# A change to a kernel

A Trainium2 kernel in Tile. Each change is traced through the code before it is run; then its result is given, and at the end why.

## The inputs

From the reference program:

~~~python
D_MODEL = 1024
BATCH = 1
SEQ = 1024
DEPTH = 2
DN_HEADS = 8
DN_DK = 64
DN_DV = 64
DN_CONV = 5
DN_CHUNK = 64
ATTN_HEADS = 8
ATTN_KV_HEADS = 2
ATTN_GROUP = ATTN_HEADS // ATTN_KV_HEADS
ATTN_HD = 64
WINDOW = 128
ATTN_BLOCK = 128
ATTN_SPAN = ATTN_BLOCK + 2 * WINDOW
D_FF = 4 * D_MODEL
NORM_EPS = 1e-6
DN_QK = DN_HEADS * DN_DK
DN_V = DN_HEADS * DN_DV
DN_CONV_CH = 2 * DN_QK + DN_V
ATTN_Q = ATTN_HEADS * ATTN_HD
ATTN_KV = ATTN_KV_HEADS * ATTN_HD
IN_SPLITS = (DN_QK, DN_QK, DN_V, DN_V, 4 * DN_HEADS, ATTN_Q, ATTN_KV, ATTN_KV, 2 * D_MODEL)
IN_COLS = 2 * DN_QK + 2 * DN_V + 4 * DN_HEADS + ATTN_Q + 2 * ATTN_KV + 2 * D_MODEL
kernel_name = "hybrid_gdn_swa_bidir_encoder"
_first_inputs = setup_inputs
_narrow_inputs = setup_inputs
~~~

The reference program's inputs, by name, type and shape:

~~~text
x: float32 [1, 1024, 1024]
w_in: float32 [2, 1024, 4896]
conv_w: float32 [2, 5, 1536]
a_log: float32 [2, 2, 8]
dt_bias: float32 [2, 2, 8]
dn_norm_w: float32 [2, 64]
attn_sink: float32 [2, 8]
w_up_a: float32 [2, 512, 1024]
w_up_b: float32 [2, 512, 1024]
w_out: float32 [2, 1024, 1024]
norm_mix_pre: float32 [2, 1024]
norm_mix_post: float32 [2, 1024]
norm_mlp_pre: float32 [2, 1024]
norm_mlp_post: float32 [2, 1024]
w_mlp_in: float32 [2, 1024, 4096]
w_mlp_out: float32 [2, 4096, 1024]
~~~

## The kernel

This version passes the check below. Parts that the changes do not touch are left out, as marked.

~~~python
import numpy as np
from contextlib import ExitStack
import concourse.bass as bass
import concourse.tile as tile
from concourse import mybir
from concourse._compat import with_exitstack
F32 = mybir.dt.float32
F32R = mybir.dt.float32r
BF16 = mybir.dt.bfloat16
AF = mybir.ActivationFunctionType
ALU = mybir.AluOpType
AX = mybir.AxisListType.X
PSUM = bass.MemoryType.PSUM
P = 128
S = 1024
D = 1024
NT = S // P
DEPTH = 2
NH = 8
NPAIR = 4
DFF = 4096
EPS = 1e-6
NEG = -1.0e4
MASKED = -1.0e30
LA_SLOTS = (4, 4, 2, 2)
LOAD_AT = (0, 2, 4)
PREP_AT = (0, 1, 3, 5)
ZIP_AT = ((1, 2, 5, 6), (2, 5, 8, 9), (7, 8, 11, 12), (7, 11, 13, 14))
ATT_EACH = 8
FILL = ((1, 4), 0, 1, 1, 2, 1, 1)
# ... lines 31 to 34 left out
DVE_LO = ("zA00", "zB00", "ub0", "ub1", "ub2", "ub3", "ua0", "ua1", "ua2", "ua3")
C4_BUFS = 5
SC_BUFS = 9
EARLY = 3
TURN_AT = (1, 3, 5, 7)
C_DQ, C_DK, C_DV, C_DZ, C_GT, C_AQ, C_AK, C_AV, C_GA, C_GB = (
# ... lines 41 to 44 left out
    same = (m // 64) == (j // 64)
# ... lines 46 to 68 left out
def trunk(ctx, tc, x, w_in, conv_w, a_log, dt_bias, dn_norm_w, attn_sink, w_up_a, w_up_b, w_out,
# ... lines 70 to 72 left out
    V, A, G, T, SY = nc.vector, nc.scalar, nc.gpsimd, nc.tensor, nc.sync
    pool = lambda name, bufs=1, **k: tc.tile_pool(name=name, bufs=bufs, reuse_waits="tile", **k)
    cst = ctx.enter_context(tc.tile_pool(name="cst", bufs=1))
    actp = ctx.enter_context(tc.tile_pool(name="actp", bufs=1, side="right"))
    psm = ctx.enter_context(tc.tile_pool(name="psm", bufs=2, space=PSUM))
    psx = ctx.enter_context(tc.tile_pool(name="psx", bufs=2, space=PSUM))
    ax_n = [0]
    def block(i, shape, dt, name):
        return actp.tile(shape, dt, tag=f"act{i}", name=name)
    def act_tile(i, name):
        return block(i, [P, 2, 8, 512], F32R, name)
    def act_form(i, name):
        return block(i, [P, 2, 2, 4, 512], F32R, name)
    mm_n, mm_tags = [0], ["m", "m", "d"]
    def ps_mm(name, tag=None):
        if tag is None:
            tag = mm_tags[mm_n[0] % len(mm_tags)]
            mm_n[0] += 1
        return psm.tile([P, 512], F32, tag=tag, bufs=1 if tag == "d" else 2, name=name)
    def ps_ax(name, tag=None):
        if tag is None:
            tag = ("a", "b", "a", "b", "c")[ax_n[0] % 5]
            ax_n[0] += 1
        return psx.tile([P, 512], F32, tag=tag, bufs=1 if tag == "c" else 2, name=name)
    ident = cst.tile([P, P], F32, name="ident")
    SY.dma_start(ident, c_ident)
    mhalf = cst.tile([P, 16], F32, name="mhalf")
    V.memset(mhalf, -0.5)
    cw = cst.tile([P, 12, 2 * 5], F32, name="cw")
    nsink = cst.tile([P, 2, NH], F32, name="nsink")
    dnw = cst.tile([P, 2, 64], F32, name="dnw")
    dtb = cst.tile([P, 2, 16], F32, name="dtb")
    rate = cst.tile([P, 2, 16], F32, name="rate")
    def params(SY):
        SY.dma_start(nsink, attn_sink.partition_broadcast(P))
        SY.dma_start(dnw, dn_norm_w.partition_broadcast(P))
        SY.dma_start(dtb, dt_bias.rearrange("l d h -> l (d h)").partition_broadcast(P))
        SY.dma_start(rate, a_log.rearrange("l d h -> l (d h)").partition_broadcast(P))
        V.tensor_scalar(nsink, nsink, -1.0, None, ALU.mult)
        V.tensor_scalar(dnw, dnw, 0.5, None, ALU.mult)
        A.activation(rate, rate, AF.Exp)
    class InOrder:
        def __init__(self, eng):
            self.eng, self.last = eng, None
        def __getattr__(self, op):
            def issue(*a, **k):
                ins = getattr(self.eng, op)(*a, **k)
                if self.last is not None:
                    tc.add_manual_dep(ins.ins, self.last.ins.name, mybir.DependencyInfo(
                        mybir.DependencyClass.NoSync, mybir.DependencyReason.DATA), reason="in order")
                self.last = ins
                return ins
            return issue
    def split(dst_hi, dst_lo, src, scale=None):
        if scale is None:
            A.copy(dst_hi, src)
            V.tensor_tensor(dst_lo, src, dst_hi, ALU.subtract)
        else:
            A.activation(dst_hi, src, AF.Copy, scale=scale)
            V.scalar_tensor_tensor(dst_lo, src, scale, dst_hi, ALU.mult, ALU.subtract)
    wu_n = [0]
    def weight_unit(wp, own, src, kk, n, name):
# ... lines 135 to 137 left out
        pw, bw = (wmain, 3) if i % (3 + own) < 3 else (wp, own)
        st = ps_.tile([P, 1024], F32, tag="st", bufs=bs, name="st_" + name)
        SY.dma_start(st[:, :kk * n].rearrange("p (k n) -> p k n", n=n), src)
        w = pw.tile([P, 2, 1024], F32R, tag="whl", bufs=bw, name="w_" + name)
        A.copy(w[:, 0, :kk * n], st[:, :kk * n])
        V.tensor_tensor(w[:, 1, :kk * n], st[:, :kk * n], w[:, 0, :kk * n], ALU.subtract)
        hi = w[:, 0, :kk * n].rearrange("p (k n) -> p k n", n=n)
        lo = w[:, 1, :kk * n].rearrange("p (k n) -> p k n", n=n)
        return hi, lo
    def mm3(o, lh, ll, rh, rl, first, last, eng=T, joins=False):
        eng.matmul(o, lhsT=lh, rhs=rh, start=first, stop=False, skip_group_check=joins)
        eng.matmul(o, lhsT=lh, rhs=rl, start=False, stop=False, skip_group_check=joins)
        eng.matmul(o, lhsT=ll, rhs=rh, start=False, stop=last, skip_group_check=joins)
    def rstd_of(pl, ss, n, inv, tagp, engines=(V, G)):
        ms = pl.tile([P, n], F32, tag=tagp + "ms", bufs=2, name=tagp + "ms")
        engines[0].tensor_scalar(ms, ss, inv, EPS, ALU.mult, ALU.add)
        r = pl.tile([P, n], F32, tag=tagp + "rs", bufs=2, name=tagp + "rs")
        engines[1].tensor_tensor(r, ms, mhalf[:, :n], ALU.pow)
        return r
    def norm_to_T(*a):
        normed_rows(*a)(T)
    def normed_rows(pl, xt, wrow, halves, t, xn, jk, bank=None):
        ss = pl.tile([P, 1], F32, tag="nss", bufs=2, name="nss")
        A.activation(jk, xt, AF.Square, accum_out=ss)
# ... lines 162 to 166 left out
        def turned(eng):
            for q in range(2):
                ps = ps_ax("ps_nT", bank)
                for k in range(4):
                    eng.transpose(ps[:, k * P:(k + 1) * P], xn[:, q, k * P:(k + 1) * P], ident)
                pv = ps.rearrange("p (k n) -> p k n", n=P)
                split(dst[:, 0, 4 * q:4 * q + 4, c0:c0 + P], dst[:, 1, 4 * q:4 * q + 4, c0:c0 + P], pv)
        return turned
    def wrow_tile(pl, src, name):
        w = pl.tile([P, D], F32, tag="wrow", bufs=2, name=name)
        SY.dma_start(w, src.partition_broadcast(P))
        return w
    class Units:
# ... lines 180 to 202 left out
        def want(self, name, loads, width):
            self.index[name] = len(self.specs)
            self.specs.append((loads, width, name))
        def trace(self, eng=SY):
            loads, width, name = self.specs[len(self.live)]
            st = wmain.tile([P, 1024], F32, tag="st", bufs=2, name="st_" + name)
            for o, n, src in loads:
                eng.dma_start(st[:, :width].rearrange("p (k n) -> p k n", n=n[0])[:, :, o:o + n[1]], src)
            w = wmain.tile([P, 2, 1024], F32R, tag="whl", bufs=3, name="w_" + name)
            if name in DVE_LO or (self.l > 0 and len(self.live) < 6):
                split(w[:, 0, :width], w[:, 1, :width], st[:, :width])
            else:
                A.copy(w[:, 0, :width], st[:, :width])
                G.tensor_tensor(w[:, 1, :width], st[:, :width], w[:, 0, :width], ALU.subtract)
            self.live.append(w)
        def ahead(self, n):
            while len(self.live) < min(len(self.specs), n):
                self.trace()
        def unit(self, name):
            self.ahead(self.index[name] + 3)
            return self.live[self.index[name]]
    wmain = ctx.enter_context(pool("W"))
    ahead_units, turns, marks = None, [], []
    hT = [act_tile(0, "hT0"), act_tile(1, "hT1")]
    x_src = x[0]
    for l in range(depth):
# ... lines 229 to 232 left out
        GR = [dr([2, NT, NH, P], f"GR{k}") for k in range(2)]
# ... lines 234 to 241 left out
        units = ahead_units or Units(l)
# ... lines 243 to 245 left out
        with ExitStack() as whole:
            unit, convs, queries, gates = units.unit, units.convs, units.queries, units.gates
            def win_unit(name):
                w = unit(name)
                return w[:, 0].rearrange("p (k n) -> p k n", n=P), w[:, 1].rearrange("p (k n) -> p k n", n=P)
            def formA(hi, lo, hf, name):
                ps = ps_mm(name)
                for k in range(8):
                    mm3(ps, hi[:, k, :], lo[:, k, :], hT[hf][:, 0, k, :], hT[hf][:, 1, k, :], k == 0, k == 7)
                return ps
            with pool(f"P1_{l}") as p1, ExitStack() as outer, ExitStack() as inner:
                pa = inner.enter_context(pool(f"PA_{l}"))
                Vs = pa.tile([P, NT, 2, 2, 64], F32R, name="Vs")
                dec = p1.tile([P, 2, NPAIR, NT], F32, name="dec")
                gsb = p1.tile([P, NT, 32], F32, name="gsb")
                Ct = p1.tile([P, 2, 2, NPAIR, NT, 2], F32, name="Ct")
                KDt = p1.tile([P, 2, NPAIR, NT, 2], F32, name="KDt")
# ... lines 263 to 282 left out
                wz = pa.tile([P, 512], F32, tag="sc2", bufs=1, name="wz")
                def z_out(ps, n, c0, t):
                    if (t, c0) == (0, 0):
                        V.tensor_copy(wz.rearrange("p (h c) -> p h c", c=64),
                                      dnw[:, l].unsqueeze(1).to_broadcast([P, NH, 64]))
                    zt = pa.tile([P, 512], F32, tag="c4", bufs=C4_BUFS, name="zt")
                    A.activation(zt[:, :n], ps[:, :n], AF.Tanh, scale=0.5)
                    V.scalar_tensor_tensor(zt[:, :n], zt[:, :n], 1.0, ps[:, :n], ALU.add, ALU.mult)
                    V.tensor_tensor(zt[:, :n], zt[:, :n], wz[:, c0:c0 + n], ALU.mult)
                    SY.dma_start(Zd[t * P:(t + 1) * P, c0:c0 + n], zt[:, :n])
                Tz = InOrder(T)
                zs_done = [0]
                def turn_at(n):
                    if l > 0 and n in TURN_AT:
                        turns.pop(0)(Tz)
                normed = [0 if l == 0 else NT]
                def need_tile(t):
                    while normed[0] <= min(t, NT - 1):
                        u = normed[0]
                        normed[0] += 1
                        xn = pa.tile([P, D], F32, tag="c4", bufs=C4_BUFS, name="xn")
                        norm_to_T(pa, xs[:, u], w0, hT, u, xn.rearrange("p (q n) -> p q n", q=2), xn)
                if l == 0:
                    w0 = pa.tile([P, S + 4], F32, tag="pad", bufs=2, name="w0")[:, 0:D]
                    xs = block(2, [P, NT, D], F32, "xs")
                    for o in ORDER0:
                        if o == "w":
                            SYo.dma_start(w0, norm_mix_pre[0].partition_broadcast(P))
                        elif o == "z":
                            units.trace(SYo)
                        elif o == "p":
                            params(SYo)
                        else:
                            SYo.dma_start(xs[:, int(o)], x[0, int(o) * P:(int(o) + 1) * P, :])
                def among(i):
                    return tc.high_priority(tc.cur_priority - marks[i]) if l > 0 and i < len(marks) else ExitStack()
                for hf in range(2):
                    zA = formB("zA", hf)
# ... lines 321 to 324 left out
                    for t, ps in formB("zB", hf):
                        z_out(ps, 176, 336, t)
                        A.copy(gsb[:, t, :], ps[:, 176:208])
                        pv = ps[:, 208:336].rearrange("p (a d) -> p a d", d=64)
                        split(Vs[:, t, :, 0, :], Vs[:, t, :, 1, :], pv)
                ctr = block(2, [P, 8192], F32R, f"ctr_{l}")
                Qk = ctr[:, 0:4096].rearrange("p (g s) -> p g s", g=4)
                Kk = [ctr[:, 4096 + 2048 * kv:6144 + 2048 * kv].rearrange("p (a s) -> p a s", a=2) for kv in range(2)]
                def key_unit():
                    hi, lo = win_unit("ak")
                    for hf in range(2):
                        ps = formA(hi, lo, hf, "ps_ak")
                        cs = slice(512 * hf, 512 * hf + 512)
                        for kv in range(2):
                            sl, so = slice(64 * kv, 64 * kv + 64), slice(64 - 64 * kv, 128 - 64 * kv)
                            kh, kl = Kk[kv][:, 0, cs], Kk[kv][:, 1, cs]
                            A.copy(kh[sl], ps[sl])
                            A.copy(kh[so], ps[sl])
                            V.tensor_tensor(kl[sl], ps[sl], kh[sl], ALU.subtract)
                            V.tensor_tensor(kl[so], ps[sl], kh[sl], ALU.subtract)
                def query_unit(a):
                    hi, lo = win_unit(f"aq{a}")
                    for hf in range(2):
                        ps = formA(hi, lo, hf, "ps_aq")
                        for e in range(2):
                            g = 2 * (a % 2) + e
                            sl, so = slice(64 * e, 64 * e + 64), slice(64 - 64 * e, 128 - 64 * e)
                            qs = Qk[:, g, 512 * hf:512 * hf + 512]
                            inv_slope = 2.0 ** (2 * a + e + 1)
                            A.activation(qs[sl], ps[sl], AF.Copy, scale=inv_slope)
                            V.scalar_tensor_tensor(qs[so], ps[sl], inv_slope, qs[sl], ALU.mult, ALU.subtract)
                        yield
                key_unit()
                if l == 0:
                    pc = ps_ax("ps_cw")
                    for o, n in ((0, 8), (8, 4)):
                        cwr = pa.tile([10, 1024], F32, tag="c4", bufs=C4_BUFS, name="cwr")
# ... lines 362 to 365 left out
                tri_a = pa.tile([P, 8, P], F32, tag="c4", bufs=C4_BUFS, name="tri_a")
                SY.dma_start(tri_a, c_tri[:, 0:8])
                dsc = pa.tile([P, 1024], F32, tag="c4", bufs=C4_BUFS, name="dsc")
                SY.dma_start(dsc[:, 0:256].rearrange("p (m j) -> p m j", j=P), c_tri[:, 8:10])
                dsd = pa.tile([P, 1024], F32, tag="c4", bufs=C4_BUFS, name="dsd")
# ... lines 371 to 419 left out
                def gate_unit(g, c, halves=(0, 1)):
                    hi, lo = win_unit(f"g{g}{c}")
                    for hf in halves:
                        ps = formA(hi, lo, hf, "ps_gt")
                        tg_ = p1.tile([P, 512], F32, tag="ev", bufs=2, name="tg")
                        A.activation(tg_, ps, AF.Tanh, scale=0.5)
                        SY.dma_start(TGd[g][c][:, 512 * hf:512 * hf + 512], tg_)
                        yield
                def conv_tile(c, name):
                    hi, lo = win_unit(name)
                    pad = pa.tile([P, S + 4], F32, tag="pad", bufs=2, name="pad")
# ... lines 431 to 435 left out
                    cv = pa.tile([P, S], F32, tag="c4", bufs=C4_BUFS, name="cv")
# ... lines 437 to 440 left out
                    th = pa.tile([P, S], F32, tag="c4", bufs=C4_BUFS, name="th")
# ... lines 442 to 445 left out
                biasf = pb.tile([P, 3 * P], F32, tag="sc", bufs=SC_BUFS, name="biasf")
                SY.dma_start(biasf, c_bias)
                biasb = pb.tile([P, 3 * P], BF16, name="biasb")
                V.tensor_copy(biasb, biasf)
                def attn_scores(kv, qb):
# ... lines 451 to 455 left out
                    st = pb.tile([P, 4, 4], F32, tag="ast", bufs=3, name="ast")
# ... lines 457 to 459 left out
                    for g in range(4):
# ... lines 461 to 463 left out
                        sc = pb.tile([P, 3 * P], F32, tag="sc", bufs=SC_BUFS, name="sc")
# ... lines 465 to 481 left out
                def attn_out(kv, qb, scs):
# ... lines 483 to 486 left out
                    for e in range(2):
                        PT = pb.tile([P, 2, 3, 2, P], F32R, tag="PT", bufs=2, name="PT")
# ... lines 489 to 499 left out
                    ot = pb.tile([64, 2, 2, P], F32, tag="ot", bufs=1, name="ot")
                    A.copy(ot, pv[64:128].rearrange("p (a e i) -> p a e i", a=2, e=2))
                    os_ = pb.tile([P, 2, P], F32, tag="os", bufs=2, name="os")
# ... lines 503 to 507 left out
                def attention(kv):
                    prev = None
                    for qb in range(NT):
                        scs = None
                        for r_ in attn_scores(kv, qb):
                            scs = r_
                            yield
                        if prev is not None:
                            yield from attn_out(*prev)
                        prev = (kv, qb, scs)
                    yield from attn_out(*prev)
                def conv_unit(nm):
                    j, p = "qkv".index(nm[1]), int(nm[2])
                    th = conv_tile(4 * j + p, nm)
                    tm = pa.tile([P, NT, P], F32, tag="c4", bufs=C4_BUFS, name="tm")
                    for q in range(2):
# ... lines 524 to 530 left out
                        sq = pb.tile([P, 512], F32, tag="sq", bufs=1, name="sq")
                        A.activation(sq, ps, AF.Square)
                        ss = pb.tile([P, 8], F32, tag="l2s", bufs=2, name="l2s")
# ... lines 534 to 539 left out
                    SY.dma_start((TMd[j][p] if j < 2 else Vvd[p]).rearrange("t p c -> p t c"), tm)
                def dense(units):
                    for nm, _ in units:
                        if nm[0] == "a":
                            yield from query_unit(int(nm[2]))
                        else:
                            conv_unit(nm)
                            yield
# ... lines 548 to 555 left out
                KQall = pk.tile([P, NPAIR, NT, 2, P], F32, tag="kq", name="KQ")
# ... lines 557 to 560 left out
                def pair_load(p):
                    for j in (1, 0):
                        tms[p, j] = p1b.tile([P, NT, P], F32, tag="tm", bufs=2, name="tm")
                        SY.dma_start(tms[p, j], TMd[j][p].rearrange("t p c -> p t c"))
# ... lines 565 to 570 left out
                Lraw, Xs, O32, Psb = (p1b.tile([P, 32, 32], F32, name=n) for n in ("Lraw", "Xs", "O32", "Psb"))
                tmpx = p1b.tile([P, 256], F32, name="tmpx")
                def pair_prep(p):
                    KQ = KQs[p]
# ... lines 575 to 580 left out
                    for tg in range(4):
                        ts_ = slice(2 * tg, 2 * tg + 2)
                        es = []
                        for d in range(2):
                            g2 = p1b.tile([P, 4, P], F32, tag="gcb", bufs=4, name="g2")
# ... lines 586 to 614 left out
                def gather(q, d):
                    Lx = Lxs[d]
                    for b in range(4):
                        src = LKd[d][2 * q:2 * q + 2, :, :, 32 * b:32 * b + 32, 32 * b:32 * b + 32]
                        SY.dma_start((Lx, Lraw)[d][32 * b:32 * b + 32], src.rearrange("r t h j i -> (r t h) j i"))
                    if d == 1:
                        A.copy(Lx, Lraw.rearrange("p j i -> p i j"))
                def inverse(q, d):
                    Lx, Xi = Lxs[d], Xis[d]
                    A.activation(Xi, (Lx.rearrange("p j i -> p i j"), Lraw)[d], AF.Copy, scale=-1.0)
                    G.memset(Xi.rearrange("p i c -> p (i c)")[:, 0:1024:33], 1.0)
                    for k in range(1, 31):
                        n, m = 31 - k, k
                        tv = tmpx[:, :n * m].rearrange("p (i c) -> p i c", c=m)
                        V.tensor_tensor(tv, Lx[:, k, k + 1:32].unsqueeze(2).to_broadcast([P, n, m]),
                                        Xi[:, k, 0:m].unsqueeze(1).to_broadcast([P, n, m]), ALU.mult)
                        V.tensor_tensor(Xi[:, k + 1:32, 0:m], Xi[:, k + 1:32, 0:m], tv, ALU.subtract)
                def turn(q, d):
                    for c in range(2):
                        bx, by = 2 * c + d, 2 * c + 1 - d
                        src = LKd[d][2 * q:2 * q + 2, :, :, 32 * bx:32 * bx + 32, 32 * by:32 * by + 32]
                        SY.dma_start(O32[32 * bx:32 * bx + 32], src.rearrange("r t h j i -> j (r t h) i"))
                    views = [Xis[d].rearrange("p i c -> p c i"), Xis[d]]
                    V.transpose(Xs.rearrange("p u y -> p y u"), views[d])
                    for e in range(2):
                        V.transpose(Yt[:, :, 32 * e:32 * e + 32].rearrange("p u y -> p y u"), views[1 - d])
                    for c in range(2):
                        by = 2 * c + 1 - d
                        G.memset(Yt[32 * by:32 * by + 32, :, 32 * d:32 * d + 32], 0.0)
# ... lines 644 to 677 left out
                for hf in range(2):
                    for kv in range(2):
                        ob = p1b.tile([P, 4, 2, P], F32, tag="tm", bufs=2, name="ob")
# ... lines 681 to 689 left out
                def blocks(step):
                    b = slots[step % 2][:, 0:6144].rearrange("p (d x) -> p d x", d=2)
                    part = lambda o, n, c: b[:, :, o:o + n].rearrange("p d (r c) -> p d r c", c=c)
                    return part(0, 512, P), part(512, 512, P), part(1024, 512, P), part(1536, 512, 64), part(2048, 1024, P)
                def load(what, step):
# ... lines 695 to 697 left out
                    for d in range(2):
# ... lines 699 to 714 left out
                        else:
                            if step in (1, 2):
                                eg = p2.tile([P, NPAIR, P], F32, tag="t2", bufs=T2_BUFS, name="eg")
                            else:
                                eg = p1.tile([P, NPAIR, P], F32, tag="ev", bufs=2, name="eg")
# ... lines 720 to 725 left out
                def gate_load():
                    c = len(tbs)
                    if c == 0:
                        tbs.append([p1.tile([P, 512], F32, tag="ev", bufs=2, name="tb0") for hf in range(2)])
                        for hf in range(2):
                            SYo.dma_start(tbs[0][hf], TGd[1][0][:, 512 * hf:512 * hf + 512])
                    elif c < 8:
                        tb = p2.tile([P, S], F32, tag="tb", bufs=2, name="tb")
                        SYo.dma_start(tb, TGd[1][c])
                        tbs.append([tb[:, 0:512], tb[:, 512:1024], tb])
# ... lines 736 to 745 left out
                St = p2.tile([P, 2, NPAIR, P], F32, name="St")
# ... lines 747 to 750 left out
                def finish_o(step):
                    os_ = [oacc(tile_of(step, d)) for d in range(2)]
                    zs = []
                    for d in range(2):
                        zs.append(p2.tile([P, 512], F32, tag="t2", bufs=T2_BUFS, name="zs"))
# ... lines 756 to 758 left out
                    sqs = [p2.tile([P, 512], F32, tag="t2", bufs=T2_BUFS, name="osq") for d in range(2)]
# ... lines 760 to 764 left out
                    for d, o in enumerate(os_):
                        Vo.tensor_tensor(zs[d], o, zs[d], ALU.mult)
                        ss = p2.tile([P, NH], F32, tag="oss", bufs=2, name="oss")
# ... lines 768 to 772 left out
                def to_T(ts_):
                    pss = []
                    for t in ts_:
                        pss.append(ps_ax("ps_oT", "a"))
                        for k in range(4):
                            To.transpose(pss[-1][:, k * P:(k + 1) * P], oacc(t)[:, k * P:(k + 1) * P], ident)
                    yield
                    for t, ps in zip(ts_, pss):
                        pv = ps.rearrange("p (k i) -> p k i", i=P)
                        hi, lo = (oaT[:, h, :, t * P:(t + 1) * P] for h in range(2))
                        Ao.copy(hi, pv)
                        Vo.tensor_tensor(lo, pv, hi, ALU.subtract)
                def prep_step(step):
                    if step >= NT:
                        return
                    for d in range(2 if step > 0 else 0):
                        t, eg = tile_of(step, d), kqes[step, d]
                        kqe = p2.tile([P, NPAIR, 2, P], F32, tag="kqe", bufs=2, name="kqe")
# ... lines 791 to 797 left out
                def scan_step(step):
# ... lines 799 to 804 left out
                    R = [bank(ps_ax("ps_scR", "a")) for d in range(2)]
                    Vb = [ps_ax("ps_scV", "b") for d in range(2)]
                    Vp = [bank(x) for x in Vb]
                    SU = [x[:, 0:256].rearrange("p (r c) -> p r c", c=64) for x in Vb]
                    rs = p2.tile([P, 2, NPAIR, P], F32, tag="rs", bufs=1, name="rs")
                    vn = p2.tile([P, 2, NPAIR, P], F32, tag="vn", bufs=1, name="vn")
# ... lines 811 to 824 left out
                    O = [bank(ps_ax("ps_scO", "c")), bank(ps_mm("ps_scO", "d"))]
# ... lines 826 to 866 left out
                def up_unit(name):
                    return unit(name).rearrange("p a (k n) -> p a k n", n=256)
                def up_steps(w_, cc, src, hf, name, eng=T, parts=((0, 512),)):
                    ps = ps_mm(name, "m")
                    cs = slice(cc * P, (cc + 1) * P)
                    for a, b in parts:
                        hs = slice(512 * hf + a, 512 * hf + b)
                        for k in range(4):
                            mm3(ps[:, a:b], w_[:, 0, k, cs], w_[:, 1, k, cs], src[:, 0, k, hs], src[:, 1, k, hs],
                                k == 0, k == 3, eng)
                            yield ps
                def up_mm(*a):
                    *_, ps = up_steps(*a)
                    return ps
# ... lines 881 to 898 left out
                def fill(n):
                    for _ in range(n):
                        next(filler, None)
# ... lines 902 to 908 left out
                for step in range(NT):
# ... lines 910 to 920 left out
                    if last:
                        oaT = pk.tile([P, 2, 4, S], F32R, tag="kq", name="oaT")
# ... lines 923 to 968 left out
                with pool(f"P3_{l}", side="right") as p3:
                    mT = [act_tile(1, "mT0"), act_tile(2, "mT1")]
                    for c2_ in range(4):
                        w_ = up_unit(f"ua{c2_}")
                        for cc in range(2):
                            c = 2 * c2_ + cc
                            for hf in range(2):
                                parts = ((0, 512),) if c > 0 else (((P, 512), (0, P)), ((0, 384), (384, 512)))[hf]
                                ps = up_mm(w_, cc, oaT, hf, "ps_ua", T, parts)
                                ta = p3.tile([P, 512], F32, tag="ta", bufs=6, name="ta")
                                SY.dma_start(ta, TGd[0][c][:, 512 * hf:512 * hf + 512])
                                mb = p3.tile([P, 512], F32, tag="mb", bufs=6, name="mb")
                                SY.dma_start(mb, MBd[c][:, 512 * hf:512 * hf + 512])
                                V.scalar_tensor_tensor(ta, ta, 1.0, ps, ALU.add, ALU.mult)
                                G.tensor_tensor(ta, ta, mb, ALU.add)
                                split(mT[hf][:, 0, c, :], mT[hf][:, 1, c, :], ta, 0.5)
        FUd = {f: dr([DFF // 256, P, 512], f"U{f}") for f in ("A12", "A11", "S1", "S2", "S4", "S3", "A22")}
        with pool(f"P5_{l}", side="right") as p5, ExitStack() as both:
            xp = both.enter_context(pool(f"X_{l}"))
            F1, F2 = act_form(0, "F1"), None
            raw23 = xp.tile([P, 2, 4, 512], F32, tag="e2", bufs=1, name="raw23")
            raw4 = xp.tile([P, 1, 4, 512], F32, tag="e1", bufs=1, name="raw4")
            def to_forms(t, xn):
                c0 = (t % 4) * P
                cs = slice(c0, c0 + P)
                pvs = []
                for q in range(2):
                    ps = ps_ax("ps_nT", "ab"[q])
                    for k in range(4):
                        T.transpose(ps[:, k * P:(k + 1) * P], xn[:, (4 * q + k) * P:(4 * q + k + 1) * P], ident)
                    pvs.append(ps.rearrange("p (k n) -> p k n", n=P))
                    if t < 4:
                        split(F1[:, q, 0, :, cs], F1[:, q, 1, :, cs], pvs[q])
                        A.copy((raw4[:, 0], raw23[:, 1])[q][:, :, cs], pvs[q])
                if t < 4:
                    return
                p12, p22 = pvs
                t1 = small().rearrange("p (k n) -> p k n", n=P)
                t2, t3, t4 = raw23[:, 0, :, cs], raw23[:, 1, :, cs], raw4[:, 0, :, cs]
                A.copy(F2[:, 0, 0, :, cs], p22)
                V.tensor_tensor(t1, p12, t4, ALU.subtract)
                A.copy(F2[:, 1, 0, :, cs], t1)
                V.tensor_tensor(F2[:, 0, 1, :, cs], p22, F2[:, 0, 0, :, cs], ALU.subtract)
                V.tensor_tensor(t2, p22, t1, ALU.subtract)
                V.tensor_tensor(F2[:, 1, 1, :, cs], t1, F2[:, 1, 0, :, cs], ALU.subtract)
                V.tensor_tensor(t4, t3, t2, ALU.subtract)
                A.copy(t3, p12)
                V.tensor_tensor(t3, p22, t3, ALU.subtract)
            def whl(i=None):
                if i is None:
                    i = wu_n[0] % 5
                    wu_n[0] += 1
                pw, bw = (wmain, 3) if i < 3 else (xp, 2)
                return pw.tile([P, 2, 1024], F32R, tag="whl", bufs=bw, name="w_m")
            def halves(src, n, w=None):
                w = whl() if w is None else w
                hi, lo = (w[:, h, 0:n].rearrange("p (k n) -> p k n", n=src.shape[-1]) for h in range(2))
                split(hi, lo, src)
                return hi, lo
            def small():
                return p5.tile([P, 512], F32, tag="sf", bufs=2, name="sf")
            def row_tile(name):
                return p5.tile([P, D], F32, tag="t4", bufs=4, name=name)
            def big_tile(name):
                return xp.tile([P, 1, 4, 512], F32, tag="sw", bufs=2, name=name)
# ... lines 1034 to 1039 left out
            def finish_rows(t, mo, ss2):
                xt = xts[:, (t % 2) * D:(t % 2 + 1) * D]
                SY.dma_start(xt, x_src[t * P:(t + 1) * P, :])
                ss = p5.tile([P, 1], F32, tag="ms1", bufs=2, name="ms1")
# ... lines 1044 to 1048 left out
                ss = p5.tile([P, 1], F32, tag="nss", bufs=2, name="nss")
# ... lines 1050 to 1054 left out
            for hf in range(2):
                if hf == 1:
                    F2 = act_form(1, "F2")
                mos = [row_tile("mo") for _ in range(4)]
                sss = [p5.tile([P, 2], F32, tag="mss", bufs=6, name="mss") for _ in range(4)]
                for ch in range(2):
                    wos = []
                    for u in range(4):
                        st = wmain.tile([P, 2, 512], F32, tag="st", bufs=2, name="st_wo")
                        SY.dma_start(st, wo[:, 2 * u:2 * u + 2, 512 * ch:512 * ch + 512])
                        wos.append(halves(st, 1024))
                    for tq in range(4):
                        t = 4 * hf + tq
                        ps = ps_mm("ps_wo")
                        for k in range(8):
                            uh, ul = wos[k // 2]
                            mm3(ps, mT[hf][:, 0, k, tq * P:(tq + 1) * P], mT[hf][:, 1, k, tq * P:(tq + 1) * P],
                                uh[:, k % 2, :], ul[:, k % 2, :], k == 0, k == 7)
                        mo = mos[tq][:, 512 * ch:512 * ch + 512]
                        A.copy(mo, ps)
                        A.activation(ps_ax("ps_jk", "c"), mo, AF.Square, accum_out=sss[tq][:, ch:ch + 1])
                        if ch == 1:
                            late.append((t, mos[tq], sss[tq]))
                            if t < 6:
                                finish_rows(*late.pop(0))
            with ExitStack():
# ... lines 1081 to 1083 left out
                NU = DFF // 256
                def wsum():
                    return wmain.tile([P, 2, 4, P], F32, tag="st", bufs=2, name="st_s")
                def forms_first(u):
                    st = wmain.tile([P, 8, P], F32, tag="st", bufs=2, name="st_e")
                    SY.dma_start(st, w1v[:, :, 256 * u:256 * u + P])
                    return halves(st, 1024)
                def load_unit(u):
                    st = big_tile("st_w1").rearrange("p a k n -> p (a k n)").rearrange("p (k n) -> p k n", n=256)
                    SY.dma_start(st, w1v[:, :, 256 * u:256 * u + 256])
                    return st
                def forms_rest(st):
                    a11, a12, a21, a22 = (st[:, 4 * j:4 * j + 4, P * i:P * i + P] for i in range(2) for j in range(2))
                    e, s = wsum(), wsum()
                    V.tensor_tensor(e[:, 0], a21, a22, ALU.add)
                    V.tensor_tensor(e[:, 1], a11, a21, ALU.subtract)
                    V.tensor_tensor(s[:, 0], e[:, 0], a11, ALU.subtract)
                    V.tensor_tensor(s[:, 1], a12, s[:, 0], ALU.subtract)
                    s13 = halves(e.rearrange("p a k n -> p (a k) n"), 1024)
                    s24 = halves(s.rearrange("p a k n -> p (a k) n"), 1024)
                    return s13, s24, halves(a22, 512)
                def product(bank, w, o, b, first):
                    for k in range(4):
                        mm3(bank, w[0][:, o + k, :], w[1][:, o + k, :], b[0][:, k, :], b[1][:, k, :],
                            first and k == 0, k == 3, To, not first)
                def u_tile():
                    return row_tile("uo")
                def squared(dst, src):
                    V.scalar_tensor_tensor(dst, src, 0.0, src, ALU.max, ALU.mult)
                lo5, hi5 = slice(0, 512), slice(512, 1024)
                b11, b21 = ([F1[:, q, h] for h in range(2)] for q in range(2))
                early = []
                def early_second():
                    wa, a, uo = early[-1]
                    product(a, wa, 4, b21, False)
                    A.copy(uo[:, lo5], a)
# ... lines 1120 to 1130 left out
                def unit_tail():
                    if tail:
                        tail.pop()()
                def begin(u):
                    st = load_unit(u)
                    wa = None if u < EARLY else halves(st[:, :, 0:P], 1024)
                    return (wa,) + forms_rest(st)
                def chain_c(u, w, x):
                    c = ps_mm("ps_c", "m")
                    product(c, w[1], 0, t1, True)
                    A.copy(x, c)
                    return c
                def more_c(c, w):
                    product(c, w[2], 4, b22, False)
                def up_unit5(u, w=None, c=None, x=None):
                    if w is None:
                        w = begin(u)
                    wa, s13, s24, w22 = w
                    was_early = u < EARLY
                    a = ps_ax("ps_a", "a")
                    if was_early:
                        uo = early[u][2]
                    else:
                        b = ps_ax("ps_b", "b")
                        uo = u_tile()
                        product(a, wa, 0, b11, True)
                        unit_tail()
                        A.copy(X[0], a)
                        product(b, wa, 4, b21, True)
                        V.tensor_tensor(uo[:, lo5], X[0], b, ALU.add)
                    def chain(dst):
                        if was_early:
                            V.tensor_tensor(dst, X[0], a, ALU.add)
                        else:
                            A.copy(dst, a)
                    ready = c is not None
                    if not ready:
                        x = X[3]
                        c = chain_c(u, w, x)
                    if was_early:
                        unit_tail()
                        A.copy(X[0], uo[:, hi5])
                    product(a, s24, 0, t2, was_early)
                    chain(X[1])
                    if not ready:
                        more_c(c, w)
                    V.tensor_tensor(uo[:, hi5], X[1], c, ALU.add)
                    squared(uo, uo)
                    SY.dma_start(FUd["A11"][u], uo[:, lo5])
                    product(a, s13, 4, t3, False)
                    chain(X[2])
                    ut = u_tile()
                    V.tensor_tensor(ut[:, hi5], X[2], x, ALU.add)
                    def last():
                        product(a, w22, 0, t4, False)
                        if was_early:
                            V.tensor_tensor(ut[:, lo5], X[0], a, ALU.add)
                        else:
                            A.copy(ut[:, lo5], a)
                        squared(ut, ut)
                        SY.dma_start(FUd["A12"][u], ut[:, lo5])
                        SY.dma_start(FUd["A22"][u], ut[:, hi5])
                        a11, a21, a12, a22 = uo[:, lo5], uo[:, hi5], ut[:, lo5], ut[:, hi5]
                        f1, f2, f4 = X[1], small(), small()
                        V.tensor_tensor(f1, a21, a22, ALU.add)
                        V.tensor_tensor(a21, a11, a21, ALU.subtract)
                        V.tensor_tensor(f2, f1, a11, ALU.subtract)
                        V.tensor_tensor(f4, a12, f2, ALU.subtract)
                        for f, v in (("S1", f1), ("S3", a21), ("S2", f2), ("S4", f4)):
                            SY.dma_start(FUd[f][u], v)
                    tail.append(last)
                F3 = act_form(2, "F3")
                b22, t1, t2, t3 = ([f[:, i, h] for h in range(2)] for f in (F2, F3) for i in range(2))
                ws = [begin(u) for u in range(2)]
                xs_ = [small(), small()]
                cs_ = []
                for w, x in zip(ws, xs_):
                    cs_.append(chain_c(0, w, x))
                    more_c(cs_[-1], w)
                t4 = None
                for src, form in ((raw23[:, 0], t2), (raw23[:, 1], t3), (raw4[:, 0], None)):
                    if form is None:
                        F4 = xp.tile([P, 2, 4, 512], F32R, tag="e2", bufs=1, name="F4")
                        form = t4 = [F4[:, h] for h in range(2)]
                    for k in range(2):
                        ks = slice(2 * k, 2 * k + 2)
                        split(form[0][:, ks], form[1][:, ks], src[:, ks])
                Xt = xp.tile([P, 1, 4, 512], F32, tag="e1", bufs=1, name="X")
                X = [Xt[:, 0, i] for i in range(4)]
                for u in range(NU):
                    up_unit5(u, *((ws[u], cs_[u], xs_[u]) if u < 2 else ()))
                unit_tail()
                acc = block(2, [P, 4, 4, 512], F32, "acc")
                NGR = 4
                sl_n = [0]
                def a_slot(final):
                    i = sl_n[0]
                    sl_n[0] += 1
                    if i % 4 < 2 or final:
                        return big_tile("fa")[:, 0]
                    return xp.tile([P, 1, 4, 512], F32, tag=("e2", "e1")[i % 2], bufs=1, name="fa")[:, 0]
# ... lines 1232 to 1234 left out
                def mlp_finish(t):
# ... lines 1236 to 1242 left out
                    junk = lambda: p5.tile([P, D], BF16, tag="sf", bufs=2, name="jk")
                    jk = junk()
                    ss = p5.tile([P, 1], F32, tag="fs1", bufs=2, name="fs1")
# ... lines 1246 to 1259 left out
                def granule(x, h, ending):
                    w = None
                    if ending and not ends:
                        both_ = xp.tile([P, 2, 2, 1024], F32R, tag="e2", bufs=1, name="w_e")
                        ends.extend([None, None, both_[:, 0], both_[:, 1]])
                    if ending:
                        w = ends[wu_n[0] % 4]
                        wu_n[0] += 1
                        if w is None:
                            w = whl(4)
                    return halves(x[:, 2 * h:2 * h + 2], 1024, w)
                PRODUCTS = (("M2", "A12", "B21", "c", True, 0), ("M1", "A11", "B11", "a", True, 0),
# ... lines 1272 to 1331 left out
def drain(g):
    for _ in g:
        pass
def weave(*gens, each):
    gens = [[g, n] for g, n in zip(gens, each)]
    while gens:
        for e in list(gens):
            for _ in range(e[1]):
                if next(e[0], StopIteration) is StopIteration:
                    gens.remove(e)
                    break
_INS = ['x', 'w_in', 'conv_w', 'a_log', 'dt_bias', 'dn_norm_w', 'attn_sink', 'w_up_a', 'w_up_b', 'w_out',
        'norm_mix_pre', 'norm_mix_post', 'norm_mlp_pre', 'norm_mlp_post', 'w_mlp_in', 'w_mlp_out']
_OUTS = [((1, 1024, 1024), 'float32')]
def kernel(**inputs):
# ... lines 1347 to 1353 left out
    def add(name, a):
        arrays[f"in_{name}_dram"] = a
        args.append(nc.dram_tensor(f"in_{name}_dram", a.shape, _mybir.dt.from_np(a.dtype), kind="ExternalInput").ap())
# ... lines 1357 to 1360 left out
    for i, (shape, dtype) in enumerate(_OUTS):
        dt = _mybir.dt.from_np(_np.dtype(dtype))
        args.append(nc.dram_tensor(f"out_{i}_dram", shape, dt, kind="ExternalOutput").ap())
# ... lines 1364 to 1369 left out
~~~

## The check

Each version is built for the chip and then run in the instruction-level simulator with its race detector on. The run must end, and the outputs must be finite and agree with the reference within bounds. A version can fail by a data race, a semaphore race, a deadlock, NaN or inf, wrong values, a read of memory that it has not written, or a refusal by the build. The simulator fills memory that was never written with NaN and refuses most reads of bytes that still belong to an earlier tile. Tile gives a tile its slot at its first write; tiles of one tag take their slots in the order in which the code first writes them, while other ready work may be reordered; a deadlock over slots is found when the kernel is built.

## Change 1, to the kernel above

~~~diff
--- before.py
+++ after.py
@@ -208,7 +208,9 @@
             st = wmain.tile([P, 1024], F32, tag="st", bufs=2, name="st_" + name)
             for o, n, src in loads:
                 eng.dma_start(st[:, :width].rearrange("p (k n) -> p k n", n=n[0])[:, :, o:o + n[1]], src)
-            w = wmain.tile([P, 2, 1024], F32R, tag="whl", bufs=3, name="w_" + name)
+            i = len(self.live)
+            pw, bw = (self.zpool, 2) if i < 12 and i % 5 > 2 else (wmain, 3)
+            w = pw.tile([P, 2, 1024], F32R, tag="whl", bufs=bw, name="w_" + name)
             if name in DVE_LO or (self.l > 0 and len(self.live) < 6):
                 split(w[:, 0, :width], w[:, 1, :width], st[:, :width])
             else:
@@ -314,6 +316,9 @@
                             params(SYo)
                         else:
                             SYo.dma_start(xs[:, int(o)], x[0, int(o) * P:(int(o) + 1) * P, :])
+                zs = ExitStack()
+                units.zpool = zs.enter_context(pool(f"PZ_{l}"))
+                units.ahead(5)
                 def among(i):
                     return tc.high_priority(tc.cur_priority - marks[i]) if l > 0 and i < len(marks) else ExitStack()
                 for hf in range(2):
@@ -327,6 +332,7 @@
                         A.copy(gsb[:, t, :], ps[:, 176:208])
                         pv = ps[:, 208:336].rearrange("p (a d) -> p a d", d=64)
                         split(Vs[:, t, :, 0, :], Vs[:, t, :, 1, :], pv)
+                zs.close()
                 ctr = block(2, [P, 8192], F32R, f"ctr_{l}")
                 Qk = ctr[:, 0:4096].rearrange("p (g s) -> p g s", g=4)
                 Kk = [ctr[:, 4096 + 2048 * kv:6144 + 2048 * kv].rearrange("p (a s) -> p a s", a=2) for kv in range(2)]
@@ -985,12 +991,16 @@
         FUd = {f: dr([DFF // 256, P, 512], f"U{f}") for f in ("A12", "A11", "S1", "S2", "S4", "S3", "A22")}
         with pool(f"P5_{l}", side="right") as p5, ExitStack() as both:
             xp = both.enter_context(pool(f"X_{l}"))
-            F1, F2 = act_form(0, "F1"), None
-            raw23 = xp.tile([P, 2, 4, 512], F32, tag="e2", bufs=1, name="raw23")
-            raw4 = xp.tile([P, 1, 4, 512], F32, tag="e1", bufs=1, name="raw4")
+            F1 = act_form(0, "F1")
+            halves_of = lambda x, i: [x[:, h, 4 * i:4 * i + 4] for h in range(2)]
+            b22, t1, t2, t3 = (halves_of(mT[j], i) for j in range(2) for i in range(2))
+            F4 = xp.tile([P, 2, 4, 512], F32R, tag="e2", bufs=1, name="F4")
+            t4 = [F4[:, h] for h in range(2)]
+            raw = xp.tile([P, 2, 2, 4, P], F32, tag="e1", bufs=1, name="raw")
             def to_forms(t, xn):
                 c0 = (t % 4) * P
                 cs = slice(c0, c0 + P)
+                r11, r21 = (raw[:, t % 2, q] for q in range(2))
                 pvs = []
                 for q in range(2):
                     ps = ps_ax("ps_nT", "ab"[q])
@@ -999,21 +1009,23 @@
                     pvs.append(ps.rearrange("p (k n) -> p k n", n=P))
                     if t < 4:
                         split(F1[:, q, 0, :, cs], F1[:, q, 1, :, cs], pvs[q])
-                        A.copy((raw4[:, 0], raw23[:, 1])[q][:, :, cs], pvs[q])
+                        A.copy((r11, r21)[q], pvs[q])
                 if t < 4:
                     return
                 p12, p22 = pvs
-                t1 = small().rearrange("p (k n) -> p k n", n=P)
-                t2, t3, t4 = raw23[:, 0, :, cs], raw23[:, 1, :, cs], raw4[:, 0, :, cs]
-                A.copy(F2[:, 0, 0, :, cs], p22)
-                V.tensor_tensor(t1, p12, t4, ALU.subtract)
-                A.copy(F2[:, 1, 0, :, cs], t1)
-                V.tensor_tensor(F2[:, 0, 1, :, cs], p22, F2[:, 0, 0, :, cs], ALU.subtract)
-                V.tensor_tensor(t2, p22, t1, ALU.subtract)
-                V.tensor_tensor(F2[:, 1, 1, :, cs], t1, F2[:, 1, 0, :, cs], ALU.subtract)
-                V.tensor_tensor(t4, t3, t2, ALU.subtract)
-                A.copy(t3, p12)
-                V.tensor_tensor(t3, p22, t3, ALU.subtract)
+                s2, s3 = (small().rearrange("p (k n) -> p k n", n=P) for _ in range(2))
+                form = lambda f: (f[0][:, :, cs], f[1][:, :, cs])
+                A.copy(form(b22)[0], p22)
+                V.tensor_tensor(r11, p12, r11, ALU.subtract)
+                A.copy(form(t1)[0], r11)
+                V.tensor_tensor(form(b22)[1], p22, form(b22)[0], ALU.subtract)
+                V.tensor_tensor(s2, p22, r11, ALU.subtract)
+                A.copy(s3, p12)
+                V.tensor_tensor(form(t1)[1], r11, form(t1)[0], ALU.subtract)
+                V.tensor_tensor(r21, r21, s2, ALU.subtract)
+                V.tensor_tensor(s3, p22, s3, ALU.subtract)
+                for f, v in ((t2, s2), (t3, s3), (t4, r21)):
+                    split(*form(f), v)
             def whl(i=None):
                 if i is None:
                     i = wu_n[0] % 5
@@ -1052,9 +1064,7 @@
                 V.scalar_tensor_tensor(mo, xt, r[:, 0:1], wpre, ALU.mult, ALU.mult)
                 to_forms(t, mo)
             late = []
-            for hf in range(2):
-                if hf == 1:
-                    F2 = act_form(1, "F2")
+            for group in ((0, 1, 4, 5), (2, 3, 6, 7)):
                 mos = [row_tile("mo") for _ in range(4)]
                 sss = [p5.tile([P, 2], F32, tag="mss", bufs=6, name="mss") for _ in range(4)]
                 for ch in range(2):
@@ -1063,13 +1073,12 @@
                         st = wmain.tile([P, 2, 512], F32, tag="st", bufs=2, name="st_wo")
                         SY.dma_start(st, wo[:, 2 * u:2 * u + 2, 512 * ch:512 * ch + 512])
                         wos.append(halves(st, 1024))
-                    for tq in range(4):
-                        t = 4 * hf + tq
+                    for tq, t in enumerate(group):
                         ps = ps_mm("ps_wo")
+                        hi, lo = (mT[t // 4][:, h, :, (t % 4) * P:(t % 4 + 1) * P] for h in range(2))
                         for k in range(8):
                             uh, ul = wos[k // 2]
-                            mm3(ps, mT[hf][:, 0, k, tq * P:(tq + 1) * P], mT[hf][:, 1, k, tq * P:(tq + 1) * P],
-                                uh[:, k % 2, :], ul[:, k % 2, :], k == 0, k == 7)
+                            mm3(ps, hi[:, k], lo[:, k], uh[:, k % 2, :], ul[:, k % 2, :], k == 0, k == 7)
                         mo = mos[tq][:, 512 * ch:512 * ch + 512]
                         A.copy(mo, ps)
                         A.activation(ps_ax("ps_jk", "c"), mo, AF.Square, accum_out=sss[tq][:, ch:ch + 1])
@@ -1191,7 +1200,7 @@
                         SY.dma_start(FUd["A12"][u], ut[:, lo5])
                         SY.dma_start(FUd["A22"][u], ut[:, hi5])
                         a11, a21, a12, a22 = uo[:, lo5], uo[:, hi5], ut[:, lo5], ut[:, hi5]
-                        f1, f2, f4 = X[1], small(), small()
+                        f1, f2, f4 = small(), small(), uo[:, lo5]
                         V.tensor_tensor(f1, a21, a22, ALU.add)
                         V.tensor_tensor(a21, a11, a21, ALU.subtract)
                         V.tensor_tensor(f2, f1, a11, ALU.subtract)
@@ -1199,22 +1208,12 @@
                         for f, v in (("S1", f1), ("S3", a21), ("S2", f2), ("S4", f4)):
                             SY.dma_start(FUd[f][u], v)
                     tail.append(last)
-                F3 = act_form(2, "F3")
-                b22, t1, t2, t3 = ([f[:, i, h] for h in range(2)] for f in (F2, F3) for i in range(2))
                 ws = [begin(u) for u in range(2)]
                 xs_ = [small(), small()]
                 cs_ = []
                 for w, x in zip(ws, xs_):
                     cs_.append(chain_c(0, w, x))
                     more_c(cs_[-1], w)
-                t4 = None
-                for src, form in ((raw23[:, 0], t2), (raw23[:, 1], t3), (raw4[:, 0], None)):
-                    if form is None:
-                        F4 = xp.tile([P, 2, 4, 512], F32R, tag="e2", bufs=1, name="F4")
-                        form = t4 = [F4[:, h] for h in range(2)]
-                    for k in range(2):
-                        ks = slice(2 * k, 2 * k + 2)
-                        split(form[0][:, ks], form[1][:, ks], src[:, ks])
                 Xt = xp.tile([P, 1, 4, 512], F32, tag="e1", bufs=1, name="X")
                 X = [Xt[:, 0, i] for i in range(4)]
                 for u in range(NU):
~~~

### Trace

1. The diff, hunk by hunk.
 - `trace`: units with `i < 12 and i % 5 > 2` (3, 4, 8, 9) take their "whl" tile from `self.zpool`, 2 slots; the others stay in `wmain`, 3 slots.
 - A pool `PZ_{l}` is opened before the z loop, and `units.ahead(5)` is called.
 - `zs.close()` follows the z loop.
 - `F2`, `F3`, `raw23`, `raw4` go. `b22, t1, t2, t3` become views of `mT`; `F4` takes tag "e2", a smaller `raw` takes "e1".
 - `to_forms` writes the forms itself, with two `small()` tiles.
 - The out-projection runs in groups (0,1,4,5) and (2,3,6,7).
 - `last()`: `f1, f2, f4` change from `X[1], small(), small()` to `small(), small(), uo[:, lo5]`.
 - The late split loop and the `F3` block are removed.

2. Is `zpool` set before unit 3 is traced? `ORDER0` and the filling of `ahead_units` are left out, so the number of units traced before `units.zpool = ...` cannot be read. `unit` calls `ahead(index + 3)`, and `wmain` has three slots, which suits at most three early traces. `__init__` is also unseen. This place stays open but gives no fault on the printed lines.

3. Can a zpool tile be read after `zs.close()`? Only indices 3, 4, 8 and 9 go there. How many units the z loop consumes sits in `formB`, left out. The bound 12 fits four `formB` calls of three units each (8 x 336 = 2688 columns per operand, over 1024-wide units). Later traces have `i >= 12` and return to `wmain`. PZ adds 2 x 8 KiB, and the later `pb` needs more in the same region (9 x 1.5 KiB for "sc" plus 12 KiB for "PT"). Nothing fails here on what is printed.

4. Are the `mT` columns free when the forms overwrite them? `to_forms(4, ...)` writes columns 0:128 of `mT[0]` and `mT[1]`, which held token tiles 0 and 4. In the first group `ch` 0 and `ch` 1 have both run for tile 0 and tile 4 before `finish_rows(4)`, since a tile is appended to `late` only at `ch == 1`. The same holds for 5 with 1, and for 6 and 7 with 2 and 3. These are writes after reads on the same tile object, which Tile orders. Tiles 6 and 7 stay in `late` as before; the lines that finish them are left out.

5. Does `raw` hold the right partner? Tile 0 fills `raw[:, 0]`, tile 1 fills `raw[:, 1]`; tiles 4 and 5 consume them; 2 and 3 refill; 6 and 7 consume. Parities match. The algebra agrees with the old code: r11 becomes p12-p11, s2 = p22-r11, r21 = p21-s2, s3 = p22-p12. Each Vector instruction has at most one PSUM tensor input, which the Trainium skill's PSUM page requires; `A.copy(s3, p12)` provides that for the last one. The view `x[:, h, 4*i:4*i+4]` is [128, 4, 512], as `product` indexes it. F4 is 16 KiB, the size of old `raw23`, and `raw` is 8 KiB, the size of old `raw4`.

6. Is overwriting `uo[:, lo5]` with `f4` right as to values? `a11` is that slice; its last readers are `a21 = a11 - a21`, `f2 = f1 - a11` and the A11 DMA. All precede the write in the code and are ordered as writes after reads. Values hold.

7. What do the "sf" slots do for the first units? Tag "sf" has `bufs=2`. `xs_ = [small(), small()]` are both first written by `A.copy(x, c)` in `chain_c`, before the unit loop, so they fill both slots.
 - Unit 0 reads `xs_[0]` in `V.tensor_tensor(ut[:, hi5], X[2], x, ALU.add)`, which releases it. Then `tail.append(last)`.
 - Unit 1 calls `unit_tail()` in its `was_early` branch. Unit 0's `last()` runs: `f1` takes the slot of `xs_[0]`.
 - `f2` needs a second slot. `f1` cannot be released first, since `V.tensor_tensor(f2, f1, a11, ALU.subtract)` reads it. So `f2` waits for `xs_[1]`.
 - `xs_[1]` has its last read in unit 1's own `V.tensor_tensor(ut[:, hi5], X[2], x, ALU.add)`, which is also the first write of unit 1's `ut`.

8. Can unit 1's `ut` get a slot meanwhile? `u_tile()` is `row_tile("uo")`, tag "t4", `bufs=4`. The early units' `uo` come from `early[u][2]`; the lines that create them are left out, but they are 1024 wide, sliced by `lo5` and `hi5` exactly like the `u_tile()` result in the other branch. With EARLY = 3, "t4" then holds uo0, uo1, uo2 and ut0: four of four.
 - uo1 is in use by unit 1, and uo2 holds unit 2's early product.
 - uo0 is read by `f2` (as `a11`) and written by `f4`.
 - ut0 is read by `f4` (as `a12`).
 So neither uo0 nor ut0 is released before `f2` runs.

9. Was the same wait present in the old code? There `f1` was `X[1]`, `f2` took the slot of `xs_[0]`, and only `f4` waited for `xs_[1]`. `f4` kept ut0 but not uo0: once `f2` and the S3 DMA had run, uo0 was released and gave ut1 its slot. ut1 then freed `xs_[1]`, and `f4` followed. The new assignment moves the blocked tile from `f4` to `f2`, and `f4` into uo0 too, so that exit is shut.

10. The cycle is therefore: ut1 waits for uo0 or ut0; both wait for `f2`; `f2` waits for `xs_[1]`; `xs_[1]` waits for the add that writes ut1. Reordering other ready work cannot break it, because every link is a data read or a slot.

11. Weighing: the `mT` reuse, `raw` parity and algebra close. The `zpool` timing rests on unseen lines and is only possible. The cycle over "sf" and "t4" holds on every schedule, provided the early `uo` tiles come from `u_tile()`, which their use strongly suggests. The forecast is that the build will find a deadlock over slots, at unit 1 of the first layer's MLP.

Verdict before the run: it deadlocks (chance of passing: 10 in 100).

### Result

The version deadlocked.

~~~text
DeadlockException: Deadlock detected!
Tile fb1_11546 (needed by I-11547, InstDMACopy from kernel.py::1281) is waiting for a slot of tag 'act1' of pool 'actp' (bufs=1); all of that tag's slots are held by mT0_7687.
Tile fb0_11059 (needed by I-11060, InstDMACopy from kernel.py::1281) is waiting for a slot of tag 'act0' of pool 'actp' (bufs=1); all of that tag's slots are held by F1_8075.
Tile sf_9173 (needed by I-9176, InstTensorTensor from kernel.py::1206) is waiting for a slot of tag 'sf' (without tag= or offset=, a tile's tag is its name) of pool 'P5_0' (bufs=2); all of that tag's slots are held by sf_9068, sf_9172.
Tile uo_9212 (needed by I-9213, InstTensorTensor from kernel.py::1192) is waiting for a slot of tag 't4' of pool 'P5_0' (bufs=4); all of that tag's slots are held by uo_8852, uo_8916, uo_8993, uo_9153.
Tile st_w1_9580 (needed by I-9581, InstDMACopy from kernel.py::1102) is waiting for a slot of tag 'sw' of pool 'X_0' (bufs=2); all of that tag's slots are held by st_w1_9316, st_w1_9448.
Tile w_m_9459 (needed by I-9460, InstTensorCopy from kernel.py::128) is waiting for a slot of tag 'whl' of pool 'X_0' (bufs=2); all of that tag's slots are held by w_m_9318, w_m_9327.
Tile w_m_9333 (needed by I-9334, InstTensorCopy from kernel.py::128) is waiting for a slot of tag 'whl' of pool 'W' (bufs=3); all of that tag's slots are held by w_m_9222, w_m_9228, w_m_9330.
If the tiles on a line above must be live at the same time, raise bufs= for their tag or give some of them another tag.
  line 1363, in kernel: with _tile.TileContext(nc, schedule_with_timeline_sim=True) as tc:
~~~

## Trying a fix

Steps 7 to 10 found this fault. `sf_9173`, needed at line 1206, is unit 0's `f2`; `sf_9068` and `sf_9172` hold "sf" as `xs_[1]` and `f1`. `uo_9212`, needed at line 1192, is unit 1's `ut`, facing four held "t4" slots. A repair must give `f1` other storage.

~~~diff
--- before.py
+++ after.py
@@ -1201,5 +1201,5 @@
                         SY.dma_start(FUd["A22"][u], ut[:, hi5])
                         a11, a21, a12, a22 = uo[:, lo5], uo[:, hi5], ut[:, lo5], ut[:, hi5]
-                        f1, f2, f4 = small(), small(), uo[:, lo5]
+                        f1, f2, f4 = ut[:, hi5], small(), uo[:, lo5]
                         V.tensor_tensor(f1, a21, a22, ALU.add)
                         V.tensor_tensor(a21, a11, a21, ALU.subtract)
~~~

`f1` now overwrites `a22`, whose remaining reader is the A22 DMA issued earlier, so `X[1]` stays free as the change wanted. `f2` takes the slot of `xs_[0]`; `f4` and its DMA follow, `ut0` and `uo0` are released and unit 1's `ut` gets a slot. Space is unchanged. The new wait on the A22 DMA closes no cycle. The risk left is a second fault behind the first, in the `zpool` timing or the lines that finish tiles 6 and 7. Chance of passing: 83 in 100.

The patched version passed the check.

The run confirms that the build finds an order and the check passes; the patched version was not run on a chip. The patch cures the fault for the check. It gives up an overlap: `f1` now waits until the A22 DMA has read `ut[:, hi5]`. "A repair must give `f1` other storage" is too strong: moving `f2`, or storing `xs_` elsewhere, would also break the circle. No run tested the `zpool`, `mT` or `raw` hunks alone.

## Why change 1 failed

The rule that decides the case comes from the message and the code: a tile waits until all accessors of a slot's holder are done, so two waits that feed each other never end, whatever the order of the ready work. Before the change `f1` lay in `X[1]` and needed no "sf" slot. `f2` could then run without unit 1's `ut`. The "sw", "whl" and "actp" lines are likely work queued behind the circle.

On a chip. The build stops while the instructions are being ordered, so no program exists and nothing reaches a chip.

The trace in hindsight. The forecast was right. Steps 7 to 10 decided it, and step 9, on why the earlier code got through, holds when recounted. Step 3 gives four `formB` calls of three units each; the printed loop does show four calls, "zA" and "zB" for each of two halves, but the count of units per call is in left-out lines, so that part is a guess, and not needed. Steps 2 and 3 rested on `__init__`, `formB` and `ORDER0`; step 8 inferred the early `uo` tiles, which the message's four `uo` holders bear out. The patched version leaves `zpool`, `mT` reuse and `raw` unchanged, and it passed.

To carry over. When a change makes a helper put its values in other rotating tiles, count the tag's live tiles at the first loop trips, where tiles made before the loop still hold slots, and ask whether an access that a holder still needs itself waits, directly or through other tiles, for a slot that the blocked instruction keeps.
